# Encoder layer with windowed attention, Fourier mixing and gated convolutional feed-forward

A Trainium2 kernel in raw Bass, and a series of changes to it. Each change is traced through the code, then its result is given.

The kernel takes two sequences of 512 tokens through layer normalisation, a mixer that joins windowed attention with a Fourier branch, a residual with a second normalisation, and a gated feed-forward stage with a short convolution. Each engine runs its own program: the sync engine issues loads, PE multiplies into eight PSUM banks, ACT copies out a high part of most operands, and DVE subtracts to get the low part. `mm3` then forms a product from three matmuls on those parts. Pool computes the Fourier butterflies, the sums of squares and the softmax division. Counting semaphores order the engines, and many SBUF buffers share bytes through fixed offsets, so those counts also decide when bytes may be reused.

## The inputs

The reference program's inputs, by name, type and shape:

~~~text
x_prompt: float32 [1, 512, 1024]
x_sample: float32 [1, 512, 1024]
ln_in_g: float32 [1024]
ln_in_b: float32 [1024]
rel_table: float32 [32, 8]
w_in: float32 [1, 1024, 1280]
attn_sink: float32 [1, 8]
w_fourier: float32 [1, 4, 128, 128]
g_attn: float32 [1, 512]
g_fourier: float32 [1, 512]
w_o: float32 [1, 1024, 1024]
ln1_g: float32 [1, 1024]
ln1_b: float32 [1, 1024]
w_up: float32 [1, 1024, 5632]
conv_w: float32 [1, 3, 5632]
conv_b: float32 [1, 5632]
w_down: float32 [1, 2816, 1024]
ln2_g: float32 [1, 1024]
ln2_b: float32 [1, 1024]
~~~

## The kernel

This version passes the check below. Parts that the changes do not touch are left out, as marked.

~~~python
import math
from contextlib import ExitStack, contextmanager
import numpy as np
import concourse.bass as bass
from concourse import mybir
F32 = mybir.dt.float32
F32R = mybir.dt.float32r
ALU = mybir.AluOpType
ACT = mybir.ActivationFunctionType
P = 128
D = 1024
SEQ = 512
NSEQ = 2
KT = D // P
TT = NSEQ * SEQ // P
TB = SEQ // P
HD = 64
HEADS = 8
KV = 2
GRP = HEADS // KV
ATTN_W = HEADS * HD
FG = 4
BUCKETS = 32
WINDOW = 128
D_FF = 2816
FT = D_FF // P
CHUNK = 2
CHUNKS = FT // CHUNK
EPS = 1e-5
ALPHA = 2.0 ** 0.25
QK_SCALE = HD ** -0.5
NEG = -1e30
RELS = 512
ORDER = (0, 2, 1, 3)
UNITS = NSEQ * TB * KV
TILES = 6
KTILE, VTILE = 0, 1
FCOL = ATTN_W + 256
V_LNIN_G, V_LNIN_B, V_LN1_G, V_LN1_B, V_GMIX = 0, 8, 16, 24, 32
class Chain:
    def __init__(self, eng, sem):
        self.eng, self.sem, self.base, self.k = eng, sem, 0, 0
    def mark(self, ins):
        ins.then_inc(self.sem, 1)
        self.k += 1
    def settle(self):
        self.eng.wait_ge(self.sem, self.base + self.k)
    @contextmanager
    def loop(self, i, start, count, per):
        first = self.base + self.k
        self.base, self.k = first + (i - start) * per, 0
        yield
        assert self.k == per, self.k
        self.base, self.k = first + count * per, 0
def unit(n):
    return n // 4, n // 2 % 2, n % 2
def key_blocks(blk):
    return [kb for kb in (blk - 1, blk, blk + 1) if 0 <= kb < TB]
def pt_before(n):
    return sum(len(key_blocks(unit(v)[0])) for v in range(n))
def qk_count(j):
    b, i = divmod(j, TILES)
    return b * 5 + (1 if i == KTILE else i)
GROUPS = [(t, h) for h in range(2) for t in range(TB)] + [(t, h) for t in range(TB, TT) for h in range(2)]
def attn_bank(g):
    return (0, 3, 4)[(g + 1) % 3]
def four_bank(g):
    return (1, 2, 5)[(g + 1) % 3]
def done_group(t):
    return max(g for g, (u, h) in enumerate(GROUPS) if u == t) + 1
def build(nc, x_prompt, x_sample, ln_in_g, ln_in_b, rel_table, w_in, attn_sink, w_fourier, g_attn,
# ... lines 72 to 74 left out
    KB = 1024
    def at(name, shape, dt, off):
        return nc.alloc_sbuf_tensor_at(name, shape, dt, offset=base + off)
# ... lines 78 to 80 left out
    R = 43 * KB + 768
    small = {"at": 40 * KB}
    def keep(name, shape):
        t = at(name, shape, F32, small["at"])
        small["at"] += (4 * int(np.prod(shape[1:])) + 31) // 32 * 32
        assert small["at"] <= R
        return t
# ... lines 88 to 165 left out
    sqA = at("sqA", [P, NSEQ, SEQ], F32, 71424)
    resid = at("resid", [P, TB, D], F32, 118528)
    woh0F = at("woh0F", [P, 4, 512], F32R, 93952)
    wor0F = at("wor0F", [P, 4, 512], F32, 85760)
    wol0F = at("wol0F", [P, 4, 512], F32R, 85760)
    woh0A = at("woh0A", [P, 4, 512], F32R, 167680)
    wor0A = at("wor0A", [P, 4, 512], F32, 175872)
    wol0A = at("wol0A", [P, 4, 512], F32R, 175872)
    woh1F = at("woh1F", [P, 4, 512], F32R, 102144)
    wor1F = at("wor1F", [P, 4, 512], F32, 110336)
    wol1F = at("wol1F", [P, 4, 512], F32R, 110336)
    woh1A = at("woh1A", [P, 4, 512], F32R, 184064)
    wor1A = at("wor1A", [P, 4, 512], F32, 159488)
    wol1A = at("wol1A", [P, 4, 512], F32R, 159488)
    mfh0 = at("mfh0", [P, FG, SEQ], F32R, 200448)
    mfl0 = at("mfl0", [P, FG, SEQ], F32R, 55040)
    mah0 = at("mah0", [P, GRP, SEQ], F32R, 151296)
    mal0 = at("mal0", [P, GRP, SEQ], F32R, 63232)
    mfh1 = at("mfh1", [P, FG, SEQ], F32R, 192256)
    mfl1 = at("mfl1", [P, FG, SEQ], F32R, 77568)
    mah1 = at("mah1", [P, GRP, SEQ], F32R, 134912)
    mal1 = at("mal1", [P, GRP, SEQ], F32R, 143104)
    x1h = [at(f"x1h{b}", [P, KT, SEQ], F32R, R + 32 * KB * b) for b in range(NSEQ)]
    x1l = [at(f"x1l{b}", [P, KT, SEQ], F32R, R + 32 * KB * b + 16 * KB) for b in range(NSEQ)]
    yE = at("yE", [P, 2, SEQ], F32, R + 152 * KB)
    up_raw = [at("up_raw0", [P, KT, 2, P], F32, R + 156 * KB), at("up_raw1", [P, KT, 2, P], F32, R + 64 * KB)]
    up_hi_t = [at(f"up_hi{u}", [P, KT, 2, P], F32R, R + 72 * KB + 16 * KB * u) for u in range(2)]
    up_lo_t = [at(f"up_lo{u}", [P, KT, 2, P], F32R, R + 80 * KB + 16 * KB * u) for u in range(2)]
    dn_raw = at("dn_raw", [P, CHUNK, D], F32, R + 104 * KB)
    dn_hi_t = at("dn_hi_t", [P, CHUNK, D], F32R, R + 112 * KB)
    dn_lo_t = at("dn_lo_t", [P, CHUNK, D], F32R, R + 120 * KB)
    g_hi_t = at("g_hi_t", [P, CHUNK, NSEQ * SEQ], F32R, R + 128 * KB)
    g_lo_t = at("g_lo_t", [P, CHUNK, NSEQ * SEQ], F32R, R + 136 * KB)
    hc = at("hc", [P, 2, NSEQ, SEQ], F32, R + 144 * KB)
# ... lines 200 to 203 left out
    rel_dram = nc.dram_tensor("rel_scratch", [HEADS, P, RELS], F32)
    xh, xl = [xh0, xh1], [xl0, xl1]
    u, Xl, Xh = [u0, u1], [Xl0, Xl1], [Xh0, Xh1]
    XSLOT = (3, 0, 4, 2)
# ... lines 208 to 210 left out
    with ExitStack() as ctx:
        ps = ctx.enter_context(nc.psum_tensor("ps", [P, 8, 512], F32))
        def sem(name):
            return ctx.enter_context(nc.semaphore(name))
        x_first, ident_in, rows_a_in, rows_b_in, const_in, rel_out, bias_in, gb_in, dn_in, y_out = [sem(n) for n in (
            "x_first", "ident_in", "rows_a_in", "rows_b_in", "const_in", "rel_out", "bias_in", "gb_in", "dn_in", "y_out")]
        x_in = [sem(f"x_in{t}") for t in range(TT)]
        xr_in = [sem(f"xr_in{t}") for t in range(TT)]
        wi_in = [sem(f"wi_in{s}") for s in range(4)]
        st_in = [sem(f"st_in{s}") for s in range(2)]
        wo_in = [sem(f"wo_in{p}") for p in range(4)]
        up_in = [sem(f"up_in{s}") for s in range(2)]
        dve_chain, pool_chain, const_set, tab_set, var_ready, rstd_ready, nmr_ready, norm_act, norm_dve, anmr_ready = [sem(n) for n in (
            "dve_chain", "pool_chain", "const_set", "tab_set", "var_ready", "rstd_ready", "nmr_ready", "norm_act", "norm_dve",
            "anmr_ready")]
        veca_ps, veca_ready, rows_ps, rows_ready, xT_ps, y_done, x_lo, wi_hi, wi_lo, f_mm, f_ps, u_out = [sem(n) for n in (
            "veca_ps", "veca_ready", "rows_ps", "rows_ready", "xT_ps", "y_done", "x_lo", "wi_hi", "wi_lo", "f_mm", "f_ps", "u_out")]
        st_hi_done, st_lo_done, proj_ps, qk_hi, qk_lo, vst_ready, v_ps, vz_hi, vz_lo, vz_zero = [sem(n) for n in (
            "st_hi_done", "st_lo_done", "proj_ps", "qk_hi", "qk_lo", "vst_ready", "v_ps", "vz_hi", "vz_lo", "vz_zero")]
        set_hi, set_lo, ab_ps, ab_hi_done, ab_lo_done, rel_ps, rel_ready, sink_ready = [sem(n) for n in (
            "set_hi", "set_lo", "ab_ps", "ab_hi_done", "ab_lo_done", "rel_ps", "rel_ready", "sink_ready")]
        bf_done, X_hi_done, X_lo_done, s1_ps, f_hi, f_lo, s2_ps, mf_lo, sq_done, sqf_done, ssf_ps, vf_ready, rf_ready = [sem(n) for n in (
            "bf_done", "X_hi_done", "X_lo_done", "s1_ps", "f_hi", "f_lo", "s2_ps", "mf_lo", "sq_done", "sqf_done", "ssf_ps",
            "vf_ready", "rf_ready")]
        s_ps, logit_done, sinkd_ready, ex_done, p_ready, pt_ps, pt_hi, pt_lo, pv_done, o_sq, o_lo, sqa_done, ssa_ps, va_ready, ra_ready = [
            sem(n) for n in ("s_ps", "logit_done", "sinkd_ready", "ex_done", "p_ready", "pt_ps", "pt_hi", "pt_lo", "pv_done", "o_sq",
                             "o_lo", "sqa_done", "ssa_ps", "va_ready", "ra_ready")]
        wo_hi, wo_lo, wf_ps, wa_ps, w_free, gb_ready, xn_ready, x0_ready, x1T_ps, y1_done, x1_lo = [sem(n) for n in (
            "wo_hi", "wo_lo", "wf_ps", "wa_ps", "w_free", "gb_ready", "xn_ready", "x0_ready", "x1T_ps", "y1_done", "x1_lo")]
        act_waited = sem("act_waited")
        up_hi, up_lo, dn_hi, dn_lo, up_ps, hc_ready, conv_done, gelu_done, g_ready, g_hi, g_lo, dn_ps, dn_free, y_ready = [sem(n) for n in (
            "up_hi", "up_lo", "dn_hi", "dn_lo", "up_ps", "hc_ready", "conv_done", "gelu_done", "g_ready", "g_hi", "g_lo", "dn_ps",
            "dn_free", "y_ready")]
        block = ctx.enter_context(nc.Block())
        x_tiles = [x.rearrange("b (t p) d -> (b t) p d", p=P)[t] for x in (x_prompt, x_sample) for t in range(TB)]
        y_tiles = [y.rearrange("b (t p) d -> (b t) p d", p=P)[t] for y in (y_prompt, y_sample) for t in range(TB)]
        win_v = w_in[0].rearrange("(k p) c -> p k c", p=P)
        up_v = w_up[0].rearrange("(k p) c -> p k c", p=P)
        dn_v = w_down[0].rearrange("(f p) n -> p f n", p=P)
        def f32(ap):
            return ap.bitcast(F32)
        def by_freq(ap):
            return ap.rearrange("p (q y x) -> p x y q", y=2, x=2)
        @block.sync
        def _(sp):
# ... lines 256 to 259 left out
            def load_wi(m):
                k = m % KT
                sp.dma_start(wir[:, m % 4, :], w_in[0, k * P:(k + 1) * P, FCOL:FCOL + SEQ]).then_inc(wi_in[m % 4], 16)
# ... lines 263 to 298 left out
            for j in range(2, 6):
                sp.wait_ge(proj_ps, j - 1)
                load_tile(j)
            sp.wait_ge(rel_ready, 1)
            sp.dma_start(rel_dram[:], rel8[:].unsqueeze(1).to_broadcast([HEADS, P, RELS])).then_inc(rel_out, 16)
            for j in range(6, 8):
                sp.wait_ge(proj_ps, j - 1)
                load_tile(j)
            for m in range(12, 16):
                sp.wait_ge(f_mm, m - 4)
                load_wi(m)
            for j in range(8, 12):
                sp.wait_ge(proj_ps, j - 1)
                load_tile(j)
            sp.wait_ge(rel_out, 16)
            sp.wait_ge(s1_ps, NSEQ * FG)
            for h in range(HEADS):
                sp.dma_start(bias8[:, h, :], bass.AP(rel_dram, h * P * RELS + P - 1, [[RELS - 1, P], [1, 3 * P]])).then_inc(bias_in, 16)
            def load_wo(p):
                cols = slice(p // 2 * 512, p // 2 * 512 + 512)
                if p % 2 == 0:
                    sp.dma_start(wor[p][:], w_o[0, ATTN_W:D, cols].rearrange("(g d) n -> d g n", d=P)).then_inc(wo_in[p], 32)
                else:
                    for kv in range(KV):
                        rows = w_o[0, kv * 256:(kv + 1) * 256, cols].rearrange("(j d) n -> d j n", d=HD)
                        sp.dma_start(wor[p][kv * HD:(kv + 1) * HD], rows).then_inc(wo_in[p], 16)
            sp.wait_ge(proj_ps, 2 * TILES)
            sp.wait_ge(ssf_ps, 1)
            load_wo(0)
            sp.wait_ge(pv_done, UNITS)
            load_wo(1)
            load_wo(2)
            load_wo(3)
            sp.dma_start(gain_bc[:], ln_in_g.partition_broadcast(P)).then_inc(gb_in, 16)
            sp.dma_start(bias_bc[:], ln_in_b.partition_broadcast(P)).then_inc(gb_in, 16)
            for t in range(TT):
                dst = resid[:, t, :] if t < TB else acc[:, t, :]
                sp.dma_start(dst, x_tiles[t]).then_inc(xr_in[t], 16)
            def load_up(c, v):
                for part in range(2):
                    col = c * (CHUNK * P) + part * D_FF + v * P
                    cs = slice(col, col + P) if isinstance(col, int) else bass.ds(col, P)
                    sp.dma_start(up_raw[v][:, :, part, :], up_v[:, :, cs]).then_inc(up_in[v], 16)
            def load_dn(c):
                rows = slice(c * CHUNK, (c + 1) * CHUNK) if isinstance(c, int) else bass.ds(c * CHUNK, CHUNK)
                sp.dma_start(dn_raw[:], dn_v[:, rows, :]).then_inc(dn_in, 16)
# ... lines 345 to 378 left out
        def _(pool):
            chain = Chain(pool, pool_chain)
            pool.memset(half_neg[:], -0.5).then_inc(const_set, 1)
            pool.memset(one_neg[:], -1.0).then_inc(const_set, 1)
            pool.memset(ones[:], 1.0).then_inc(const_set, 1)
            pool.wait_ge(const_set, 3)
            def ln_rstd(t, done):
                pool.wait_ge(var_ready, done + t + 1)
                pool.tensor_tensor(rstd[:, t:t + 1], ve[:, t:t + 1], half_neg[:, 0:1], ALU.pow).then_inc(rstd_ready, 1)
            def butterfly(b):
                s = u[b]
                pool.wait_ge(u_out, (b + 1) * TB)
                pool.tensor_tensor(s[:, 4], s[:, 0], s[:, 2], ALU.subtract).then_inc(bf_done, 1)
                pool.wait_ge(bf_done, b * 6 + 1)
                pool.tensor_tensor(s[:, 0], s[:, 0], s[:, 2], ALU.add).then_inc(bf_done, 1)
                pool.wait_ge(bf_done, b * 6 + 2)
                pool.tensor_tensor(s[:, 2], s[:, 1], s[:, 3], ALU.subtract).then_inc(bf_done, 1)
                pool.wait_ge(bf_done, b * 6 + 3)
                pool.tensor_tensor(s[:, 1], s[:, 1], s[:, 3], ALU.add).then_inc(bf_done, 1)
                pool.wait_ge(bf_done, b * 6 + 4)
                pool.tensor_tensor(s[:, 3], s[:, 0], s[:, 1], ALU.add).then_inc(bf_done, 1)
                pool.wait_ge(bf_done, b * 6 + 5)
                pool.tensor_tensor(s[:, 0], s[:, 0], s[:, 1], ALU.subtract).then_inc(bf_done, 1)
            def zero_values(b):
                pool.wait_ge(vst_ready, b + 1)
                pool.memset(f32(vzh[b][:, :, HD:2 * HD]), 0.0).then_inc(vz_zero, 1)
                pool.memset(f32(vzl[b][:, :, HD:2 * HD]), 0.0).then_inc(vz_zero, 1)
            def four_squares(b, g):
                pool.wait_ge(sq_done, b * FG + g + 1)
                if g > 1:
                    pool.wait_ge(sqf_done, b * 3 + g - 1)
                if g < FG - 1:
                    pool.tensor_tensor(sqF[:, b, :], sqF[:, b, :], sqw[:], ALU.add).then_inc(sqf_done, 1)
                else:
                    by_q = "p (x y q) -> p x y q"
                    pool.tensor_tensor(by_freq(sqN[:, b, :]), sqF[:, b, :].rearrange(by_q, x=2, y=2),
                                       sqw[:].rearrange(by_q, x=2, y=2), ALU.add).then_inc(sqf_done, 1)
            for t in range(TT):
                ln_rstd(t, 0)
            butterfly(0)
            zero_values(0)
            butterfly(1)
            for g in range(1, FG):
                four_squares(0, g)
            zero_values(1)
            for g in range(1, FG):
                four_squares(1, g)
            pool.wait_ge(vf_ready, 1)
            pool.tensor_tensor(rf[:], vf[:], half_neg[:], ALU.pow).then_inc(rf_ready, 1)
            def normalise(n):
                blk, b, kv = unit(n)
                s = n % 3
                width = len(key_blocks(blk)) * P
                pool.wait_ge(logit_done, 4 * n + 4)
                pool.tensor_tensor(sinkd[:, s, :], sink8[:, kv * GRP:(kv + 1) * GRP], negm[:, s, :], ALU.add).then_inc(sinkd_ready, 1)
                pool.wait_ge(ex_done, 5 * (n + 1))
                chain.mark(pool.tensor_tensor(den[:, s, :], rowsum[:, s, :], sinke[:, s, :], ALU.add))
                chain.settle()
                chain.mark(pool.tensor_tensor(rden[:, s, :], den[:, s, :], one_neg[:], ALU.pow))
                chain.settle()
                for j in range(GRP):
                    pool.tensor_scalar(prob[:, s, j, 0:width], prob[:, s, j, 0:width], rden[:, s, j:j + 1], 1.0,
                                       ALU.mult, ALU.mult).then_inc(p_ready, 1)
            def attn_squares(e):
                blk, b = divmod(e, NSEQ)
                pool.wait_ge(o_sq, e + 1)
                chain.mark(pool.tensor_tensor(sqa[:, 0:256], sqa[:, 0:256], sqa[:, 256:512], ALU.add))
                chain.settle()
                pool.tensor_tensor(sqA[:, b, blk * P:(blk + 1) * P], sqa[:, 0:P], sqa[:, P:256], ALU.add).then_inc(sqa_done, 1)
            for s in range(-2, UNITS + 1):
                if s + 2 < UNITS:
                    normalise(s + 2)
                if s >= 1 and s % 2 == 0:
                    attn_squares(s // 2 - 1)
            pool.wait_ge(va_ready, 1)
            pool.tensor_tensor(ra[:], va[:], half_neg[:], ALU.pow).then_inc(ra_ready, 1)
            def residual(n, t, dst):
                chain.mark(pool.tensor_tensor(dst, dst, gain_bc[:], ALU.mult))
                chain.settle()
                pool.tensor_tensor(dst, dst, bias_bc[:], ALU.add).then_inc(x0_ready, 1)
# ... lines 459 to 474 left out
        def _(pe):
            def mm3(out, whi, wlo, xhi, xlo, start, stop):
                pe.matmul(out, whi, xhi, start=start, stop=False)
                pe.matmul(out, whi, xlo, start=False, stop=False)
                return pe.matmul(out, wlo, xhi, start=False, stop=stop)
# ... lines 480 to 513 left out
            def project(j, h):
                b, i = divmod(j, TILES)
                bank = 4 + j % 2
                if h == 0:
                    if j == 0:
                        pe.wait_ge(veca_ready, 1)
                    elif j >= 2:
                        if (j - 2) % TILES == VTILE:
                            pe.wait_ge(vst_ready, (j - 2) // TILES + 1)
                        else:
                            pe.wait_ge(qk_lo, qk_count(j - 2))
# ... lines 525 to 528 left out
                if h:
                    last.then_inc(proj_ps, 1)
            def turn_values(b):
                bank = (0, 7)[b]
                pe.wait_ge(vst_ready, b + 1)
                if b:
                    pe.wait_ge(mf_lo, FG)
                    pe.wait_ge(sq_done, FG)
                else:
                    pe.wait_ge(u_out, 1)
# ... lines 539 to 574 left out
            def to_freq(n):
# ... lines 576 to 579 left out
                else:
                    pe.wait_ge(f_lo, 2 * (n - 1))
                pe.wait_ge(X_lo_done, 4 * (b + 1))
                pe.wait_ge(set_lo, 3)
                for i in range(2):
                    c = slice(256 * i, 256 * i + 256)
                    mm3(even[:, c], Xh[b][:, i, g, :], Xl[b][:, XSLOT[i], g, :], tr_hi[:, c], tr_lo[:, c], True, True)
                for i in range(2, 4):
                    c = slice(512 * (i - 1), 512 * i)
                    last = mm3(odd, Xh[b][:, i, g, :], Xl[b][:, XSLOT[i], g, :], tr_hi[:, c], tr_lo[:, c], i == 2, i == 3)
                last.then_inc(s1_ps, 1)
            def to_channels(n):
                b, g = divmod(n, FG)
                bank = 6 + n % 2
                if n >= 2:
                    pe.wait_ge(mf_lo, n - 1)
                    pe.wait_ge(sq_done, n - 1)
                else:
                    pe.wait_ge(y_done, 2 * KT)
                if n == 5:
                    pe.wait_ge(vz_lo, 4)
                pe.wait_ge(f_lo, 2 * (n + 1))
                for c in range(2):
                    last = mm3(ps[:, bank, :], ab_hi[:, g, c, :], ab_lo[:, g, c, :], Fh[:, c].rearrange("p e q -> p (e q)"),
                               Fl[:, c].rearrange("p e q -> p (e q)"), c == 0, c == 1)
                last.then_inc(s2_ps, 1)
            def four_square_sums():
                pe.wait_ge(sqf_done, 6)
                pe.wait_ge(mf_lo, 7)
                pe.wait_ge(const_set, 3)
                for t in range(TT):
                    q = t % TB * P
                    last = pe.matmul(ps[:, 6, t:t + 1], sqN[:, t // TB, q:q + P], ones[:], start=True, stop=True)
                last.then_inc(ssf_ps, 1)
            def scores(n, j):
                blk, b, kv = unit(n)
# ... lines 616 to 619 left out
                if j == 0:
                    if n == 0:
                        pe.wait_ge(f_lo, 16)
                        pe.wait_ge(qk_lo, 5)
                    elif n == 2:
                        pe.wait_ge(qk_lo, 10)
                if s >= 3:
                    pe.wait_ge(logit_done, s - 2)
                mm3(ps[:, s % 3, 0:len(kbs) * P], qkh[b][rows, j, blk * P:(blk + 1) * P], qkl[b][rows, j, blk * P:(blk + 1) * P],
                    qkh[b][rows, 4, keys], qkl[b][rows, 4, keys], True, True).then_inc(s_ps, 1)
            def turn_probs(n, i):
                if i == 0:
                    pe.wait_ge(p_ready, 4 * n + 4)
                    if n == 0:
                        pe.wait_ge(qk_lo, 10)
                    else:
                        pe.wait_ge(pt_lo, pt_before(n))
                for j in range(GRP):
                    last = pe.transpose(ps[:, 3 + i, j * P:(j + 1) * P], prob[:, n % 3, j, i * P:(i + 1) * P], ident[:])
                last.then_inc(pt_ps, 1)
            def weigh_values(n):
                blk, b, kv = unit(n)
                kbs = key_blocks(blk)
                e = n // 2
                if n == 0:
                    pe.wait_ge(vz_lo, 4)
                    pe.wait_ge(vz_zero, 4)
                    pe.wait_ge(vf_ready, 1)
                if n == 2:
                    pe.wait_ge(mf_lo, 8)
                    pe.wait_ge(sq_done, 8)
                if kv == 0 and e >= 2:
                    pe.wait_ge(o_sq, e - 1)
                    pe.wait_ge(o_lo, e - 1)
                for i, kb in enumerate(kbs):
                    pe.wait_ge(pt_lo, pt_before(n) + i + 1)
                    last = mm3(ps[:, 6 + b, :], vzh[b][:, kb, kv * HD:kv * HD + P], vzl[b][:, kb, kv * HD:kv * HD + P],
                               pTh[:, n % 2, i, :], pTl[:, n % 2, i, :], kv == 0 and i == 0, kv == 1 and i == len(kbs) - 1)
                last.then_inc(pv_done, 1)
            def out_four(g):
                t, h = GROUPS[g]
                b, tok = t // TB, slice(t % TB * P, (t % TB + 1) * P)
                if g == 0:
                    pe.wait_ge(logit_done, 63)
                elif g == 1:
                    pe.wait_ge(pt_lo, pt_before(12))
                elif g == 2:
                    pe.wait_ge(logit_done, 64)
                else:
                    pe.wait_ge(w_free, g - 2)
# ... lines 670 to 674 left out
            def out_attn(g):
                t, h = GROUPS[g]
                b, tok = t // TB, slice(t % TB * P, (t % TB + 1) * P)
                if g < 3:
                    pe.wait_ge(pt_lo, pt_before(UNITS))
                    pe.wait_ge(logit_done, 64)
                    pe.wait_ge(o_lo, 2 * (t % TB) + b + 1)
                elif g == 3:
                    pe.wait_ge(o_lo, 8)
                for k in range(4):
                    pe.wait_ge(wo_lo, 8 * h + 4 + k + 1)
# ... lines 686 to 688 left out
            def attn_square_sums():
                pe.wait_ge(sqa_done, 8)
                pe.wait_ge(o_sq, 8)
                pe.wait_ge(o_lo, 8)
                for t in range(TT):
                    q = t % TB * P
                    last = pe.matmul(ps[:, 7, t:t + 1], sqA[:, t // TB, q:q + P], ones[:], start=True, stop=True)
                last.then_inc(ssa_ps, 1)
            to_freq(0)
            project(6, 0)
# ... lines 699 to 747 left out
            def turn_x1(b, k):
                i = b * KT + k
                if i == 0:
                    pe.wait_ge(va_ready, 1)
                if k == 0:
                    pe.wait_ge(norm_dve, 1 + TB + TB * (b + 1))
# ... lines 754 to 764 left out
            def up_first(b, part, k):
                pe.wait_ge(x1_lo, b * KT + k + 1)
                last = mm3(ps[:, 2 * b + part, :], up_hi_t[0][:, k, part, :], up_lo_t[0][:, k, part, :], x1h[b][:, k, :], x1l[b][:, k, :],
                           k == 0, k == KT - 1)
                if k == KT - 1:
                    last.then_inc(up_ps, 1)
# ... lines 771 to 788 left out
            def up(c, v):
                for b in range(NSEQ):
                    for part in range(2):
                        bank = 2 * b + part
                        pe.wait_ge(conv_done, c * 8 + v * 4 - 3 + bank)
                        for k in range(KT):
                            if k % 4 == 0:
# ... lines 796 to 835 left out
        def _(dve):
            chain = Chain(dve, dve_chain)
            def lo_part(out, full, hi, done):
                dve.tensor_tensor(out, full, f32(hi), ALU.subtract).then_inc(done, 1)
            def stats_half(t, h):
                chain.mark(dve.bn_stats(bn[:, t % 2, h, :], acc[:, t, h * 512:(h + 1) * 512]))
            def stats_end(t):
                chain.settle()
                chain.mark(dve.bn_aggr(mv[:, t, :], bn[:, t % 2, :, :]))
                chain.settle()
                dve.tensor_scalar(ve[:, t:t + 1], mv[:, t, 1:2], EPS, None, ALU.add).then_inc(var_ready, 1)
            def ln_norm(t, n):
                dve.wait_ge(rstd_ready, n * TT + t + 1)
                dve.tensor_scalar(acc[:, t, :], acc[:, t, :], mv[:, t, 0:1], rstd[:, t:t + 1],
                                  ALU.subtract, ALU.mult).then_inc(norm_dve, 1)
            def shift(t):
                dve.wait_ge(rstd_ready, t + 1)
                dve.scalar_tensor_tensor(out=nmr[:, t:t + 1], in0=mv[:, t, 0:1], scalar=-1.0, in1=rstd[:, t:t + 1],
                                         op0=ALU.mult, op1=ALU.mult).then_inc(nmr_ready, 1)
            def wi_low(m):
                dve.wait_ge(wi_hi, m + 1)
                lo_part(wil[:, m % 4, :], wir[:, m % 4, :], wih[:, m % 4, :], wi_lo)
            def st_low(j):
                for h in range(2):
                    ks = slice(4 * h, 4 * h + 4)
                    dve.wait_ge(st_hi_done, 2 * j + h + 1)
                    lo_part(st_lo[:, j % 2, ks, :], st_raw[:, j % 2, ks, :], st_hi[:, j % 2, ks, :], st_lo_done)
            def x_low(b, k):
                i = b * KT + k
                dve.wait_ge(y_done, i + 1)
                lo_part(xl[b][:, k, :], yA[:, k % 2, :], xh[b][:, k, :], x_lo)
# ... lines 867 to 874 left out
            def values_low(b):
                vps = ps[:, (0, 7)[b], :].rearrange("p (t c) -> p t c", t=TB)
                dve.wait_ge(vz_hi, 2 * b + 2)
                for kv in range(KV):
                    cols = slice(kv * 128, kv * 128 + HD)
                    lo_part(vzl[b][:, :, cols], vps[:, :, kv * HD:(kv + 1) * HD], vzh[b][:, :, cols], vz_lo)
# ... lines 881 to 945 left out
            def x_parts_low(b):
                for i in (2, 3, 0, 1):
                    dve.wait_ge(X_hi_done, 4 * b + (3, 4, 1, 2)[i])
                    lo_part(Xl[b][:, XSLOT[i]], u[b][:, XSLOT[i]], Xh[b][:, i], X_lo_done)
            for k in range(KT):
                if k + 2 < KT:
                    wi_low(KT + k + 2)
                if k == 2:
                    x_parts_low(0)
                if k == 4:
                    st_low(7)
            def freq_low(n):
                for odd in range(2):
                    dve.wait_ge(f_hi, 2 * n + odd + 1)
                    src = ps[:, 2 * (n % 2) + odd, :].rearrange("p (e c q) -> p c e q", e=2, c=2)
                    lo_part(Fl[:, :, 2 * odd:2 * odd + 2, :], src, Fh[:, :, 2 * odd:2 * odd + 2, :], f_lo)
            def four_low(n):
                b, g = divmod(n, FG)
                dve.wait_ge(sq_done, n + 1)
                src = ps[:, 6 + n % 2, :].rearrange("p (x y q) -> p x y q", x=2, y=2)
                lo_part(by_freq(mfl[b][:, g, :]), src, by_freq(mfh[b][:, g, :]), mf_lo)
            freq_low(0)
            four_low(0)
            freq_low(1)
            proj_low(6)
            four_low(1)
            freq_low(2)
            st_low(8)
            four_low(2)
            freq_low(3)
            x_parts_low(1)
# ... lines 977 to 992 left out
            def logits(n, j):
                blk, b, kv = unit(n)
                kbs = key_blocks(blk)
                width = len(kbs) * P
                first = (kbs[0] - blk + 1) * P
                h = kv * GRP + j
                if n >= 3 and j == 0:
                    dve.wait_ge(pt_ps, pt_before(n - 2))
                dve.wait_ge(s_ps, GRP * n + j + 1)
                dve.tensor_tensor_reduce(prob[:, n % 3, j, 0:width], ps[:, (GRP * n + j) % 3, 0:width],
                                         bias8[:, h, first:first + width], -1.0, nsink8[:, h:h + 1],
                                         ALU.add, ALU.min, negm[:, n % 3, j:j + 1]).then_inc(logit_done, 1)
            def probs_low(n, i):
                dve.wait_ge(pt_hi, pt_before(n) + i + 1)
                lo_part(pTl[:, n % 2, i, :], ps[:, 3 + i, :], pTh[:, n % 2, i, :], pt_lo)
            def attn_low(e):
                blk, b = divmod(e, NSEQ)
                dve.wait_ge(o_sq, e + 1)
                cols = slice(blk * P, (blk + 1) * P)
                lo_part(mal[b][:, :, cols], ps[:, 6 + b, :].rearrange("p (j q) -> p j q", j=GRP), mah[b][:, :, cols], o_lo)
            def wo_low(p, k):
                dve.wait_ge(wo_hi, 4 * p + k + 1)
                gain = V_GMIX + (4 if p % 2 == 0 else 0) + k
                dve.scalar_tensor_tensor(out=wol[p][:, k, :], in0=wor[p][:, k, :], scalar=vec[:, gain:gain + 1], in1=f32(woh[p][:, k, :]),
                                         op0=ALU.mult, op1=ALU.subtract).then_inc(wo_lo, 1)
            dve.wait_ge(bias_in, 16 * HEADS)
            dve.wait_ge(sink_ready, 1)
            for j in range(GRP):
                logits(0, j)
            dve.wait_ge(ssf_ps, 1)
            dve.tensor_scalar(vf[:], ps[:, 6, 0:TT], 1.0 / (FG * P), EPS, ALU.mult, ALU.add).then_inc(vf_ready, 1)
            proj_low(11)
            for j in range(GRP):
                logits(1, j)
            for n in range(UNITS + 1):
                for j in range(GRP):
                    if n + 2 < UNITS:
                        logits(n + 2, j)
                    if n < UNITS and j < len(key_blocks(unit(n)[0])):
                        probs_low(n, j)
                if n >= 1 and n % 2 == 0:
# ... lines 1034 to 1037 left out
            for k in range(4):
                wo_low(1, k)
            dve.wait_ge(ssa_ps, 1)
            dve.tensor_scalar(va[:], ps[:, 7, 0:TT], 1.0 / ATTN_W, EPS, ALU.mult, ALU.add).then_inc(va_ready, 1)
            def out_add(g):
                t, h = GROUPS[g]
                cols = slice(512 * h, 512 * h + 512)
                dve.wait_ge(wf_ps, g + 1)
                if g == 0:
                    dve.wait_ge(rf_ready, 1)
                    dve.wait_ge(ra_ready, 1)
                if t < TB:
                    chain.mark(dve.tensor_scalar(acc[:, t, cols], ps[:, four_bank(g), :], rf[:, t:t + 1], None, ALU.mult))
# ... lines 1051 to 1067 left out
            def x1_low(b, k):
                i = b * KT + k
                dve.wait_ge(y1_done, i + 1)
                lo_part(x1l[b][:, k, :], yE[:, k % 2, :], x1h[b][:, k, :], x1_lo)
            def up_low(c, v, h):
                ks = slice(4 * h, 4 * h + 4)
                dve.wait_ge(up_hi, c * 4 + v * 2 + h + 1)
                lo_part(up_lo_t[v][:, ks], up_raw[v][:, ks], up_hi_t[v][:, ks], up_lo)
# ... lines 1076 to 1089 left out
            def split_dn(c, hi, lo):
                for f in range(CHUNK):
                    dve.wait_ge(dn_hi, c * 2 + f + 1)
                    lo_part(lo[:, f, :], dn_raw[:, f, :], hi[:, f, :], dn_lo)
            def tap(c, v, part, r):
                col = c * CHUNK + v + part * FT
                return taps[:, r, bass.ds(col, 1) if not isinstance(col, int) else slice(col, col + 1)]
            def conv_left(c, v, b, part):
                dve.wait_ge(hc_ready, c * 8 + v * 4 + b * 2 + part + 1)
                chain.mark(dve.scalar_tensor_tensor(out=hc[:, part, b, 1:SEQ], in0=ps[:, 2 * b + part, 0:SEQ - 1], scalar=tap(c, v, part, 0),
                                                    in1=hc[:, part, b, 1:SEQ], op0=ALU.mult, op1=ALU.add))
            def conv_right(c, v, b, part):
                dve.scalar_tensor_tensor(out=hc[:, part, b, 0:SEQ - 1], in0=ps[:, 2 * b + part, 1:SEQ], scalar=tap(c, v, part, 1),
                                         in1=hc[:, part, b, 0:SEQ - 1], op0=ALU.mult, op1=ALU.add).then_inc(conv_done, 1)
            def conv(c, v, b):
                for part in range(2):
                    conv_left(c, v, b, part)
                chain.settle()
                for part in range(2):
                    conv_right(c, v, b, part)
# ... lines 1110 to 1115 left out
            def add_down(c, t, half):
                dve.wait_ge(dn_ps, c * 16 + 2 * t + half + 1)
                cols = slice(half * 512, (half + 1) * 512)
                dve.tensor_tensor(acc[:, t, cols], ps[:, 4 + (2 * t + half) % 4, :], acc[:, t, cols], ALU.add).then_inc(dn_free, 1)
# ... lines 1120 to 1186 left out
        def _(act):
            def copy(out, in_, done=None, scale=1.0):
                ins = act.activation(out, in_, ACT.Copy, scale=scale) if scale != 1.0 else act.activation(out, in_, ACT.Copy)
                if done is not None:
                    ins.then_inc(done, 1)
                return ins
# ... lines 1193 to 1195 left out
            def norm_x(t):
                act.wait_ge(nmr_ready, t + 1)
                act.activation(acc[:, t, :], acc[:, t, :], ACT.Identity, bias=nmr[:, t:t + 1], scale=rstd[:, t:t + 1]).then_inc(norm_act, 1)
            def wi_high(m):
                act.wait_ge(wi_in[m % 4], 16 * (m // 4 + 1))
                copy(wih[:, m % 4, :], wir[:, m % 4, :], wi_hi)
            def st_high(j):
                act.wait_ge(st_in[j % 2], 32 * (j // 2 + 1))
                if j >= 2:
                    act.wait_ge(proj_ps, j - 1)
                for h in range(2):
                    ks = slice(4 * h, 4 * h + 4)
# ... lines 1208 to 1216 left out
            def proj_high(j):
                b, i = divmod(j, TILES)
                act.wait_ge(proj_ps, j + 1)
                src = ps[:, 4 + j % 2, :]
                if i == KTILE:
# ... lines 1222 to 1226 left out
            def values_high(b):
                act.wait_ge(v_ps, b + 1)
                vps = ps[:, (0, 7)[b], :].rearrange("p (t c) -> p t c", t=TB)
                for kv in range(KV):
                    copy(vzh[b][:, :, kv * 128:kv * 128 + HD], vps[:, :, kv * HD:(kv + 1) * HD], vz_hi)
            def blocks_out(b):
                for m in range(TB):
                    act.wait_ge(f_ps, b * TB + m + 1)
                    copy(u[b][:, m].rearrange("p g c -> p (g c)"), ps[:, m, :], u_out)
# ... lines 1236 to 1283 left out
            def x_parts_high(b):
                for i, ready in ((2, 1), (3, 3), (0, 5), (1, 6)):
                    act.wait_ge(bf_done, 6 * b + ready)
                    copy(Xh[b][:, i], u[b][:, XSLOT[i]], X_hi_done)
            for k in range(KT):
                if k + 2 < KT:
# ... lines 1290 to 1294 left out
            blocks_out(1)
            def freq_high(n):
                act.wait_ge(s1_ps, n + 1)
                if n:
                    act.wait_ge(s2_ps, n)
                for odd in range(2):
                    src = ps[:, 2 * (n % 2) + odd, :].rearrange("p (e c q) -> p c e q", e=2, c=2)
                    copy(Fh[:, :, 2 * odd:2 * odd + 2, :], src, f_hi)
            def four_high(n):
                b, g = divmod(n, FG)
                act.wait_ge(s2_ps, n + 1)
                bank = 6 + n % 2
                copy(by_freq(mfh[b][:, g, :]), ps[:, bank, :].rearrange("p (x y q) -> p x y q", x=2, y=2))
                if g >= 1 and n >= 2:
                    act.wait_ge(sqf_done, b * 3 + g - 1)
                act.activation(sqF[:, b, :] if g == 0 else sqw[:], ps[:, bank, :], ACT.Square).then_inc(sq_done, 1)
            freq_high(0)
            four_high(0)
            freq_high(1)
            proj_high(6)
            four_high(1)
            freq_high(2)
            st_high(8)
            four_high(2)
            freq_high(3)
            proj_high(7)
# ... lines 1321 to 1337 left out
            def exp(n, j):
                blk, b, kv = unit(n)
                width = len(key_blocks(blk)) * P
                act.wait_ge(logit_done, GRP * n + j + 1)
                act.activation(prob[:, n % 3, j, 0:width], prob[:, n % 3, j, 0:width], ACT.Exp, bias=negm[:, n % 3, j:j + 1], scale=-1.0,
                               accum_out=rowsum[:, n % 3, j:j + 1]).then_inc(ex_done, 1)
            def exp_sink(n):
                act.wait_ge(sinkd_ready, n + 1)
                act.activation(sinke[:, n % 3, :], sinkd[:, n % 3, :], ACT.Exp).then_inc(ex_done, 1)
            def probs_high(n, i):
                act.wait_ge(pt_ps, pt_before(n) + i + 1)
                if n >= 2 and i == 0:
                    act.wait_ge(pv_done, n - 1)
                copy(pTh[:, n % 2, i, :], ps[:, 3 + i, :], pt_hi)
            def attn_high(e):
                blk, b = divmod(e, NSEQ)
                act.wait_ge(pv_done, 2 * e + 2)
                copy(mah[b][:, :, blk * P:(blk + 1) * P], ps[:, 6 + b, :].rearrange("p (j q) -> p j q", j=GRP))
                if e:
                    act.wait_ge(sqa_done, e)
                act.activation(sqa[:], ps[:, 6 + b, :], ACT.Square).then_inc(o_sq, 1)
            def wo_high(p, k):
                if k == 0:
                    act.wait_ge(wo_in[p], 32)
                gain = V_GMIX + (4 if p % 2 == 0 else 0) + k
                act.activation(woh[p][:, k, :], wor[p][:, k, :], ACT.Copy, scale=vec[:, gain:gain + 1]).then_inc(wo_hi, 1)
            for j in range(GRP):
                exp(0, j)
            exp_sink(0)
            proj_high(11)
# ... lines 1368 to 1370 left out
            for n in range(UNITS + 1):
                for j in range(GRP):
                    if n < UNITS and j < len(key_blocks(unit(n)[0])):
                        probs_high(n, j)
                    if n + 2 < UNITS:
# ... lines 1376 to 1383 left out
            def residual_norm(t):
                act.wait_ge(xr_in[t], 16)
                dst = resid[:, t, :] if t < TB else acc[:, t, :]
                act.activation(dst, dst, ACT.Identity, bias=anmr[:, t:t + 1], scale=arstd[:, t:t + 1]).then_inc(xn_ready, 1)
# ... lines 1388 to 1422 left out
            def split_dn_last(c):
                act.wait_ge(dn_in, c * 16 + 16)
                act.wait_ge(up_ps, c * 8 + 4)
                for f in range(CHUNK):
                    copy(dn_hi_z[:, f, :], dn_raw[:, f, :], dn_hi)
# ... lines 1428 to 1438 left out
            def gelu(c, v, b):
                act.wait_ge(conv_done, c * 8 + v * 4 + b * 2 + 2)
                act.activation(hc[:, 0, b, :], hc[:, 0, b, :], ACT.Gelu).then_inc(gelu_done, 1)
# ... lines 1442 to 1447 left out
            def gated_hi_last(c, v, b):
                act.wait_ge(g_ready, c * 4 + v * 2 + b + 1)
                act.wait_ge(up_lo, c * 4 + 4)
                copy(g_hi_z[v][:, b * SEQ:(b + 1) * SEQ], hc[:, 0, b, :], g_hi)
# ... lines 1452 to 1503 left out
def position_dft():
    r = np.arange(P)[:, None]
    q = np.arange(P)[None, :]
    angle = [2 * np.pi * ((r * (4 * q + e)) % SEQ) / SEQ for e in range(4)]
    c, s = [np.cos(a) for a in angle], [np.sin(a) for a in angle]
    return np.concatenate([c[0], -s[0], c[2], -s[2], c[1], -s[1], c[3], -s[3], -s[1], -c[1], s[3], c[3]], axis=1).astype(np.float32)
def channel_dft():
    c = np.arange(P)
    angle = 2 * np.pi * ((c[:, None] * c[None, :]) % P) / P
    return (np.stack([np.cos(angle), np.sin(angle)], axis=1) / math.sqrt(SEQ * P)).astype(np.float32)
# ... lines 1514 to 1523 left out
_INS = ["x_prompt", "x_sample", "ln_in_g", "ln_in_b", "rel_table", "w_in", "attn_sink", "w_fourier", "g_attn",
        "g_fourier", "w_o", "ln1_g", "ln1_b", "w_up", "conv_w", "conv_b", "w_down", "ln2_g", "ln2_b"]
def kernel(**inputs):
# ... lines 1527 to 1534 left out
    args = [nc.dram_tensor(name, a.shape, mybir.dt.from_np(a.dtype), kind="ExternalInput").ap() for name, a in arrays.items()]
    outs = [nc.dram_tensor(name, (1, SEQ, D), F32, kind="ExternalOutput").ap() for name in ("out_prompt", "out_sample")]
# ... lines 1537 to 1540 left out
~~~

## The check

Each version is built for the chip and then run in the instruction-level simulator with its race detector on. The run must end, and the outputs must be finite and agree with the reference within bounds. A version can fail by a data race (a PSUM bank conflict among them), a semaphore race, a deadlock, NaN or inf, wrong values, a read of memory that it has not written, or a refusal by the build. The simulator fills memory that was never written with NaN and refuses most reads of bytes that still belong to an earlier tile.

## Change 1, to the kernel above

~~~diff
--- before.py
+++ after.py
@@ -229,11 +229,11 @@
             "st_hi_done", "st_lo_done", "proj_ps", "qk_hi", "qk_lo", "vst_ready", "v_ps", "vz_hi", "vz_lo", "vz_zero")]
         set_hi, set_lo, ab_ps, ab_hi_done, ab_lo_done, rel_ps, rel_ready, sink_ready = [sem(n) for n in (
             "set_hi", "set_lo", "ab_ps", "ab_hi_done", "ab_lo_done", "rel_ps", "rel_ready", "sink_ready")]
-        bf_done, X_hi_done, X_lo_done, s1_ps, f_hi, f_lo, s2_ps, mf_lo, sq_done, sqf_done, ssf_ps, vf_ready, rf_ready = [sem(n) for n in (
-            "bf_done", "X_hi_done", "X_lo_done", "s1_ps", "f_hi", "f_lo", "s2_ps", "mf_lo", "sq_done", "sqf_done", "ssf_ps",
+        bf_done, X_hi_done, X_lo_done, s1_ps, f_hi, f_lo, s2_ps, mf_hi, mf_lo, sq_done, sqf_done, ssf_ps, vf_ready, rf_ready = [sem(n) for n in (
+            "bf_done", "X_hi_done", "X_lo_done", "s1_ps", "f_hi", "f_lo", "s2_ps", "mf_hi", "mf_lo", "sq_done", "sqf_done", "ssf_ps",
             "vf_ready", "rf_ready")]
-        s_ps, logit_done, sinkd_ready, ex_done, p_ready, pt_ps, pt_hi, pt_lo, pv_done, o_sq, o_lo, sqa_done, ssa_ps, va_ready, ra_ready = [
-            sem(n) for n in ("s_ps", "logit_done", "sinkd_ready", "ex_done", "p_ready", "pt_ps", "pt_hi", "pt_lo", "pv_done", "o_sq",
+        s_ps, logit_done, sinkd_ready, ex_done, p_ready, pt_ps, pt_hi, pt_lo, pv_done, o_hi, o_sq, o_lo, sqa_done, ssa_ps, va_ready, ra_ready = [
+            sem(n) for n in ("s_ps", "logit_done", "sinkd_ready", "ex_done", "p_ready", "pt_ps", "pt_hi", "pt_lo", "pv_done", "o_hi", "o_sq",
                              "o_lo", "sqa_done", "ssa_ps", "va_ready", "ra_ready")]
         wo_hi, wo_lo, wf_ps, wa_ps, w_free, gb_ready, xn_ready, x0_ready, x1T_ps, y1_done, x1_lo = [sem(n) for n in (
             "wo_hi", "wo_lo", "wf_ps", "wa_ps", "w_free", "gb_ready", "xn_ready", "x0_ready", "x1T_ps", "y1_done", "x1_lo")]
@@ -322,8 +322,7 @@
                     for kv in range(KV):
                         rows = w_o[0, kv * 256:(kv + 1) * 256, cols].rearrange("(j d) n -> d j n", d=HD)
                         sp.dma_start(wor[p][kv * HD:(kv + 1) * HD], rows).then_inc(wo_in[p], 16)
-            sp.wait_ge(proj_ps, 2 * TILES)
-            sp.wait_ge(ssf_ps, 1)
+            sp.wait_ge(s2_ps, NSEQ * FG)
             load_wo(0)
             sp.wait_ge(pv_done, UNITS)
             load_wo(1)
@@ -389,15 +388,11 @@
                 s = u[b]
                 pool.wait_ge(u_out, (b + 1) * TB)
                 pool.tensor_tensor(s[:, 4], s[:, 0], s[:, 2], ALU.subtract).then_inc(bf_done, 1)
-                pool.wait_ge(bf_done, b * 6 + 1)
                 pool.tensor_tensor(s[:, 0], s[:, 0], s[:, 2], ALU.add).then_inc(bf_done, 1)
-                pool.wait_ge(bf_done, b * 6 + 2)
                 pool.tensor_tensor(s[:, 2], s[:, 1], s[:, 3], ALU.subtract).then_inc(bf_done, 1)
-                pool.wait_ge(bf_done, b * 6 + 3)
                 pool.tensor_tensor(s[:, 1], s[:, 1], s[:, 3], ALU.add).then_inc(bf_done, 1)
                 pool.wait_ge(bf_done, b * 6 + 4)
                 pool.tensor_tensor(s[:, 3], s[:, 0], s[:, 1], ALU.add).then_inc(bf_done, 1)
-                pool.wait_ge(bf_done, b * 6 + 5)
                 pool.tensor_tensor(s[:, 0], s[:, 0], s[:, 1], ALU.subtract).then_inc(bf_done, 1)
             def zero_values(b):
                 pool.wait_ge(vst_ready, b + 1)
@@ -961,7 +956,7 @@
                     lo_part(Fl[:, :, 2 * odd:2 * odd + 2, :], src, Fh[:, :, 2 * odd:2 * odd + 2, :], f_lo)
             def four_low(n):
                 b, g = divmod(n, FG)
-                dve.wait_ge(sq_done, n + 1)
+                dve.wait_ge(mf_hi, n + 1)
                 src = ps[:, 6 + n % 2, :].rearrange("p (x y q) -> p x y q", x=2, y=2)
                 lo_part(by_freq(mfl[b][:, g, :]), src, by_freq(mfh[b][:, g, :]), mf_lo)
             freq_low(0)
@@ -1007,7 +1002,7 @@
                 lo_part(pTl[:, n % 2, i, :], ps[:, 3 + i, :], pTh[:, n % 2, i, :], pt_lo)
             def attn_low(e):
                 blk, b = divmod(e, NSEQ)
-                dve.wait_ge(o_sq, e + 1)
+                dve.wait_ge(o_hi, e + 1)
                 cols = slice(blk * P, (blk + 1) * P)
                 lo_part(mal[b][:, :, cols], ps[:, 6 + b, :].rearrange("p (j q) -> p j q", j=GRP), mah[b][:, :, cols], o_lo)
             def wo_low(p, k):
@@ -1304,8 +1299,8 @@
                 b, g = divmod(n, FG)
                 act.wait_ge(s2_ps, n + 1)
                 bank = 6 + n % 2
-                copy(by_freq(mfh[b][:, g, :]), ps[:, bank, :].rearrange("p (x y q) -> p x y q", x=2, y=2))
-                if g >= 1 and n >= 2:
+                copy(by_freq(mfh[b][:, g, :]), ps[:, bank, :].rearrange("p (x y q) -> p x y q", x=2, y=2), mf_hi)
+                if g >= 2:
                     act.wait_ge(sqf_done, b * 3 + g - 1)
                 act.activation(sqF[:, b, :] if g == 0 else sqw[:], ps[:, bank, :], ACT.Square).then_inc(sq_done, 1)
             freq_high(0)
@@ -1352,7 +1347,7 @@
             def attn_high(e):
                 blk, b = divmod(e, NSEQ)
                 act.wait_ge(pv_done, 2 * e + 2)
-                copy(mah[b][:, :, blk * P:(blk + 1) * P], ps[:, 6 + b, :].rearrange("p (j q) -> p j q", j=GRP))
+                copy(mah[b][:, :, blk * P:(blk + 1) * P], ps[:, 6 + b, :].rearrange("p (j q) -> p j q", j=GRP), o_hi)
                 if e:
                     act.wait_ge(sqa_done, e)
                 act.activation(sqa[:], ps[:, 6 + b, :], ACT.Square).then_inc(o_sq, 1)
~~~

The change lets `four_low` and `attn_low` wait on new semaphores `mf_hi` and `o_hi`, loosens the waits before `load_wo(0)` and `sqw` writes, and removes four of the `bf_done` waits in `butterfly`. Two things are to be checked: whether Pool's last read of `sqw` for one sequence is ordered before `four_high` overwrites it for the next, and whether `butterfly`'s remaining waits order every dependent access to `u[b]`.

`four_high` waits on `sqf_done` only under `if g >= 2:`. At n = 5, where b = 1 and g = 1, it writes `sqw` once `s2_ps` is 6. `to_channels(5)` posts that after `sq_done` 4, the count that starts `four_squares(0, 3)` on Pool. The third `sqf_done`, which ends that read of `sqw`, is not awaited, so this order is lost. `four_low` on `mf_hi` also reads a PSUM bank that ACT is still squaring. Both come late: `to_freq(0)` needs `X_lo_done`, which rests on `bf_done` from `butterfly(0)`.

In `butterfly(0)` the second operation reads `s[:, 2]` to add it into `s[:, 0]`. The third writes `s[:, 2]` without reading it. The last wait before both is `u_out`; the wait for 4 stands before the fifth operation. Queue position alone separates this read from a write that does not read its own bytes, and the race detector does not take that as order. This pair alone would not harm a chip, since each Q7 core finishes its share of an instruction, on its own 16 partitions, before the next.

Verdict: it fails with a data race.

Result: the version failed with a data race.

~~~text
RaceCondition: Single-core race (core 0)
WRITE(u0_102) without proper synchronization with prior op READ(u0_102) which is Pool instruction #18, but this WRITE is only synchronized with Pool instructions through #15.
Prior Instruction I-399 :  PL TensorTensor out=[dt.float32@u0_102_set:[[2560, 128], [1, 512]]] in=[dt.float32@u0_102_set:[[2560, 128], [1, 512]], dt.float32@u0_102_set+1024:[[2560, 128], [1, 512]]] op=AluOpType.add  update:S[bf_done]++1
Current Instruction I-400 :  PL TensorTensor out=[dt.float32@u0_102_set+1024:[[2560, 128], [1, 512]]] in=[dt.float32@u0_102_set+512:[[2560, 128], [1, 512]], dt.float32@u0_102_set+1536:[[2560, 128], [1, 512]]] op=AluOpType.subtract  update:S[bf_done]++1
~~~

## Change 2, to the kernel above

~~~diff
--- before.py
+++ after.py
@@ -229,11 +229,11 @@
             "st_hi_done", "st_lo_done", "proj_ps", "qk_hi", "qk_lo", "vst_ready", "v_ps", "vz_hi", "vz_lo", "vz_zero")]
         set_hi, set_lo, ab_ps, ab_hi_done, ab_lo_done, rel_ps, rel_ready, sink_ready = [sem(n) for n in (
             "set_hi", "set_lo", "ab_ps", "ab_hi_done", "ab_lo_done", "rel_ps", "rel_ready", "sink_ready")]
-        bf_done, X_hi_done, X_lo_done, s1_ps, f_hi, f_lo, s2_ps, mf_lo, sq_done, sqf_done, ssf_ps, vf_ready, rf_ready = [sem(n) for n in (
-            "bf_done", "X_hi_done", "X_lo_done", "s1_ps", "f_hi", "f_lo", "s2_ps", "mf_lo", "sq_done", "sqf_done", "ssf_ps",
+        bf_done, X_hi_done, X_lo_done, s1_ps, f_hi, f_lo, s2_ps, mf_hi, mf_lo, sq_done, sqf_done, ssf_ps, vf_ready, rf_ready = [sem(n) for n in (
+            "bf_done", "X_hi_done", "X_lo_done", "s1_ps", "f_hi", "f_lo", "s2_ps", "mf_hi", "mf_lo", "sq_done", "sqf_done", "ssf_ps",
             "vf_ready", "rf_ready")]
-        s_ps, logit_done, sinkd_ready, ex_done, p_ready, pt_ps, pt_hi, pt_lo, pv_done, o_sq, o_lo, sqa_done, ssa_ps, va_ready, ra_ready = [
-            sem(n) for n in ("s_ps", "logit_done", "sinkd_ready", "ex_done", "p_ready", "pt_ps", "pt_hi", "pt_lo", "pv_done", "o_sq",
+        s_ps, logit_done, sinkd_ready, ex_done, p_ready, pt_ps, pt_hi, pt_lo, pv_done, o_hi, o_sq, o_lo, sqa_done, ssa_ps, va_ready, ra_ready = [
+            sem(n) for n in ("s_ps", "logit_done", "sinkd_ready", "ex_done", "p_ready", "pt_ps", "pt_hi", "pt_lo", "pv_done", "o_hi", "o_sq",
                              "o_lo", "sqa_done", "ssa_ps", "va_ready", "ra_ready")]
         wo_hi, wo_lo, wf_ps, wa_ps, w_free, gb_ready, xn_ready, x0_ready, x1T_ps, y1_done, x1_lo = [sem(n) for n in (
             "wo_hi", "wo_lo", "wf_ps", "wa_ps", "w_free", "gb_ready", "xn_ready", "x0_ready", "x1T_ps", "y1_done", "x1_lo")]
@@ -322,8 +322,7 @@
                     for kv in range(KV):
                         rows = w_o[0, kv * 256:(kv + 1) * 256, cols].rearrange("(j d) n -> d j n", d=HD)
                         sp.dma_start(wor[p][kv * HD:(kv + 1) * HD], rows).then_inc(wo_in[p], 16)
-            sp.wait_ge(proj_ps, 2 * TILES)
-            sp.wait_ge(ssf_ps, 1)
+            sp.wait_ge(s2_ps, NSEQ * FG)
             load_wo(0)
             sp.wait_ge(pv_done, UNITS)
             load_wo(1)
@@ -961,7 +960,7 @@
                     lo_part(Fl[:, :, 2 * odd:2 * odd + 2, :], src, Fh[:, :, 2 * odd:2 * odd + 2, :], f_lo)
             def four_low(n):
                 b, g = divmod(n, FG)
-                dve.wait_ge(sq_done, n + 1)
+                dve.wait_ge(mf_hi, n + 1)
                 src = ps[:, 6 + n % 2, :].rearrange("p (x y q) -> p x y q", x=2, y=2)
                 lo_part(by_freq(mfl[b][:, g, :]), src, by_freq(mfh[b][:, g, :]), mf_lo)
             freq_low(0)
@@ -1007,7 +1006,7 @@
                 lo_part(pTl[:, n % 2, i, :], ps[:, 3 + i, :], pTh[:, n % 2, i, :], pt_lo)
             def attn_low(e):
                 blk, b = divmod(e, NSEQ)
-                dve.wait_ge(o_sq, e + 1)
+                dve.wait_ge(o_hi, e + 1)
                 cols = slice(blk * P, (blk + 1) * P)
                 lo_part(mal[b][:, :, cols], ps[:, 6 + b, :].rearrange("p (j q) -> p j q", j=GRP), mah[b][:, :, cols], o_lo)
             def wo_low(p, k):
@@ -1304,8 +1303,8 @@
                 b, g = divmod(n, FG)
                 act.wait_ge(s2_ps, n + 1)
                 bank = 6 + n % 2
-                copy(by_freq(mfh[b][:, g, :]), ps[:, bank, :].rearrange("p (x y q) -> p x y q", x=2, y=2))
-                if g >= 1 and n >= 2:
+                copy(by_freq(mfh[b][:, g, :]), ps[:, bank, :].rearrange("p (x y q) -> p x y q", x=2, y=2), mf_hi)
+                if g >= 2:
                     act.wait_ge(sqf_done, b * 3 + g - 1)
                 act.activation(sqF[:, b, :] if g == 0 else sqw[:], ps[:, bank, :], ACT.Square).then_inc(sq_done, 1)
             freq_high(0)
@@ -1352,7 +1351,7 @@
             def attn_high(e):
                 blk, b = divmod(e, NSEQ)
                 act.wait_ge(pv_done, 2 * e + 2)
-                copy(mah[b][:, :, blk * P:(blk + 1) * P], ps[:, 6 + b, :].rearrange("p (j q) -> p j q", j=GRP))
+                copy(mah[b][:, :, blk * P:(blk + 1) * P], ps[:, 6 + b, :].rearrange("p (j q) -> p j q", j=GRP), o_hi)
                 if e:
                     act.wait_ge(sqa_done, e)
                 act.activation(sqa[:], ps[:, 6 + b, :], ACT.Square).then_inc(o_sq, 1)
~~~

The change lets `four_low` and `attn_low` wait on new semaphores `mf_hi` and `o_hi`, makes `load_wo(0)` wait on `s2_ps`, and limits the `sqf_done` wait in `four_high` to `g >= 2`. Two things are to be checked: whether every earlier use of `wor0F`'s bytes has ended once `s2_ps` reaches `NSEQ * FG`, and whether each write of `sqw` follows Pool's read of its previous contents.

`s2_ps` rises once per `to_channels` call, so 8 shows that all Fourier matmuls into channels have ended. It counts none of the 12 projections behind `proj_ps`, nor `ssf_ps`. The tile loads on the same queue already wait for `proj_ps` 10, so the load of `wor0F` has lost its own waits for the last two projections and for `ssf_ps`.

`sqw` is written for g = 1, 2 and 3. For g of 2 or 3 the wait for `b * 3 + g - 1` covers Pool's previous read. At n = 5, with b = 1 and g = 1, nothing waits for `sqf_done` 3, so `four_squares(0, 3)` can still be reading. This order is lost too, at the sixth `s2_ps`.

An earlier step already breaks. `four_high(0)` reads `ps[:, 6, :]` twice: the copy posts `mf_hi`, then the `ACT.Square` posts `sq_done`. `four_low(0)` waits for `mf_hi` 1 and reads the same bank on DVE, with no order against the square. The Trainium skill's page "PSUM — Partial Sum Buffer" says that two engines in one bank and quadrant collide, reads against reads included.

Verdict: it fails with a data race.

Result: the version failed with a data race.

~~~text
PsumBankConflict: PSUM bank conflict (core 0): DVE READ(ps) and the earlier Activation READ(ps) both use PSUM bank 6, partitions 0-31, and nothing orders them: the earlier instruction is Activation instruction #102 and engine DVE is only synchronized with Activation instructions through #101. Two engines may not access one 2048-byte PSUM bank within the same 32-partition quadrant at the same time, reads included and whether or not their bytes overlap (here partitions 0-127 on Activation and 0-127 on DVE): the bank is one single-ported RAM per partition and the hardware does not arbitrate. On trn2 the NEFF runs to completion and NRT reports TRAINIUM_NC_ERROR_TYPE_PSUM_COLLISION (NRT_EXEC_COMPLETED_WITH_ERR, code 1004), a colliding read can return corrupted data and a colliding Activation or DVE write is mostly dropped; measured for every pairing of a PE write, an Activation read or write and a DVE read or write in one block, clean across quadrants and across banks. Order the two with a semaphore wait, or put them on different banks. (neuron-cc's scheduler fences such pairs, in a pass concourse does not run; Tile serializes the accesses to each PSUM bank.)
[cut]
~~~

## Change 3, to the kernel above

~~~diff
--- before.py
+++ after.py
@@ -397,7 +397,6 @@
                 pool.tensor_tensor(s[:, 1], s[:, 1], s[:, 3], ALU.add).then_inc(bf_done, 1)
                 pool.wait_ge(bf_done, b * 6 + 4)
                 pool.tensor_tensor(s[:, 3], s[:, 0], s[:, 1], ALU.add).then_inc(bf_done, 1)
-                pool.wait_ge(bf_done, b * 6 + 5)
                 pool.tensor_tensor(s[:, 0], s[:, 0], s[:, 1], ALU.subtract).then_inc(bf_done, 1)
             def zero_values(b):
                 pool.wait_ge(vst_ready, b + 1)
~~~

The change removes Pool's wait for `bf_done` to reach `b * 6 + 5` before the last subtraction in `butterfly`. Two things are to be checked: whether the addition into `s[:, 3]` reads `s[:, 0]` before the subtraction overwrites it without that wait, and whether a `bf_done` count of `6 * b + 5` still tells `x_parts_high` that `s[:, 3]` is complete.

The fifth operation reads `s[:, 0]` and `s[:, 1]` and writes `s[:, 3]`; the sixth reads the same two and writes `s[:, 0]`. The wait for `b * 6 + 4` makes both inputs complete before either starts, and the sixth never reads `s[:, 3]`. Only the overwrite of `s[:, 0]` is left. By the Trainium skill's page "GPSIMD Engine Reference", core k serves its own 16 partitions and starts an instruction once its share of the previous one is finished. The subtraction also works in place, so each write follows its own read of that element, which follows the addition's read. The first place holds.

`x_parts_high` copies slot 3 at count `6 * b + 5` and slot 0 at `6 * b + 6`, as `XSLOT` is `(3, 0, 4, 2)`. Four increments are in before the fifth operation. An instruction completes when all eight cores are done, and every core finishes the addition before the subtraction, so the fifth increment is the addition's. The subtraction does not write `s[:, 3]`, and slot 0 is copied only after the sixth.

Verdict: it passes the check.

Result: the version passed the check.
